# Two-layer trunk: latent attention, gated FFNs, gated linear recurrence, RMS norms

A Trainium2 kernel in Tile, and a series of changes to it. Each change is traced through the code, then its result is given.

The kernel keeps the residual stream `hall` in SBUF as 16 blocks of [128, 272] and streams the weight blocks of `specs` through the six-buffer tag "raw". The Scalar engine rounds each weight block to a high F32R part in "wh" and the Vector engine writes the remainder in "wl", so that `mm3` forms each product from three matmuls, or from two where `both` joins the high and low inputs. `done(i)` drops its handle on one weight block and issues the split and load of later ones. The attention loop runs over 16 heads with scores, softmax, transposes and value products one or two steps behind the projections; feed-forward blocks and the recurrence follow once `att.close()` has freed `apool`. Semaphores come from the tile framework, and `tc.manual_schedule()` leaves each engine's instructions in the printed order, so every slot has to be freed by work that does not stand behind its next writer.

## The inputs

The reference program's inputs, by name, type and shape:

~~~text
x: float32 [1, 256, 2048]
meta_tokens: float32 [16, 2048]
norm_mix: float32 [2, 2048]
norm_ffn: float32 [2, 2048]
norm_final: float32 [2048]
mla_w_in: float32 [1, 2048, 1088]
mla_q_norm: float32 [1, 512]
mla_kv_norm: float32 [1, 512]
mla_w_uq: float32 [1, 512, 3072]
mla_w_ukv: float32 [1, 512, 4096]
mla_w_o: float32 [1, 2048, 2048]
lru_w_in: float32 [1, 2048, 4096]
lru_conv_w: float32 [1, 4, 2048]
lru_conv_b: float32 [1, 2048]
lru_w_gate_a: float32 [1, 16, 128, 128]
lru_b_gate_a: float32 [1, 16, 128]
lru_w_gate_x: float32 [1, 16, 128, 128]
lru_b_gate_x: float32 [1, 16, 128]
lru_lambda: float32 [1, 2048]
lru_w_o: float32 [1, 2048, 2048]
ffn_w_gu: float32 [2, 2048, 11264]
ffn_w_down: float32 [2, 5632, 2048]
~~~

## The kernel

This version passes the check below.

~~~python
from contextlib import ExitStack
import numpy as np
import concourse.bass as bass
import concourse.tile as tile
from concourse import mybir
from concourse._compat import with_exitstack
F32 = mybir.dt.float32
F32R = mybir.dt.float32r
AF = mybir.ActivationFunctionType
ALU = mybir.AluOpType
P = 128
D = 2048
KD = D // P
SEQ = 256
META = 16
T = SEQ + META
CHUNK = 64
HEADS = 16
LORA = 512
KL = LORA // P
NOPE = 128
ROPE = 64
VH = 128
DFF = 5632
NF = DFF // P
CONV_W = 4
EPS = 1e-6
NEG = -1e30
SCALE = (NOPE + ROPE) ** -0.5
LRU_C = 8.0
FGROUPS = [(0, 16), (16, 32), (32, 44)]
LRU_GROUP = 4
QA, QB, QC = 0, META, META + 2 * CHUNK
VEC = {}
_n = 0
for _name, _w in [("gm0", KD), ("gf0", KD), ("gm1", KD), ("gf1", KD), ("gfin", KD),
                  ("qn", KL), ("kvn", KL), ("cw", CONV_W * KD), ("cb", KD),
                  ("ba", KD), ("bx", KD), ("lam", KD)]:
    VEC[_name] = _n
    _n += _w
NVEC = _n
CST = {}
_n = 0
for _name, _w in [("id", P), ("km", 2)]:
    CST[_name] = (_n, _n + _w)
    _n += _w
NCST = _n
RAW_BUFS = 6
W_BUFS = 6
@with_exitstack
def trunk(ctx: ExitStack, tc: tile.TileContext, a: dict):
    nc = tc.nc
    ctx.enter_context(tc.manual_schedule())
    cpool = ctx.enter_context(tc.tile_pool(name="cpool", bufs=1))
    xpool = ctx.enter_context(tc.tile_pool(name="xpool", bufs=1))
    wpool = ctx.enter_context(tc.tile_pool(name="wpool", bufs=3))
    tmp = ctx.enter_context(tc.tile_pool(name="tmp", bufs=2))
    ps_acc = ctx.enter_context(tc.tile_pool(name="ps_acc", bufs=4, space=bass.MemoryType.PSUM))
    vec = cpool.tile([P, NVEC], F32, name="vec")
    cst = cpool.tile([P, NCST], F32, name="cst")
    ones = cpool.tile([P, P], F32, name="ones")
    nc.gpsimd.memset(ones, 1.0)
    def v(name, i=0, n=1):
        c = VEC[name] + i
        return vec[:, c:c + n]
    def c(name):
        lo, hi = CST[name]
        return cst[:, lo:hi]
    ident = c("id")
    specs = []
    def add(ap, idx, cuts=None):
        base = len(specs)
        for i in idx:
            n = ap.shape[2]
            cc = cuts or (0, n // 2, n)
            for lo, hi in zip(cc, cc[1:]):
                specs.append((ap[i][:, lo:hi], hi - lo))
        return base
    b_win = add(a["w_in"], range(2 * KL + 1))
    b_att = len(specs)
    for j in range(HEADS // 2):
        add(a["w_att"], [j], [P * KL * x for x in (0, 2, 4, 5, 7)])
    b_wo = add(a["w_o"], range(KD))
    def add_ffn(l):
        gb, db = [], []
        for g, (f0, f1) in enumerate(FGROUPS):
            gb.append(add(a["w_gu"], range((l * NF + f0) * 2, (l * NF + f1) * 2)))
            db.append(add(a[f"w_dn{g}"], range(l * KD, (l + 1) * KD)))
        return gb, db
    ffn0 = add_ffn(0)
    b_xb, b_yb = {}, {}
    for n0 in range(0, KD, LRU_GROUP):
        for e, d in enumerate((b_xb, b_yb)):
            for n in range(n0, n0 + LRU_GROUP):
                d[n] = add(a["w_lin"], [2 * n + e])
    b_lo = add(a["w_lo"], range(KD))
    ffn1 = add_ffn(1)
    RAW, W, GATE = {}, {}, {}
    def tt(name, tag=None, bufs=None, n=T, dt=F32, pool=None):
        return (pool or tmp).tile([P, n], dt, tag=tag or name, name=name, bufs=bufs)
    def split(src, xh, xl):
        nc.scalar.copy(xh, src)
        nc.vector.tensor_tensor(xl, src, xh.bitcast(F32), op=ALU.subtract)
    def split_x(src, g, x, lo=0):
        xh, xl = x[0], x[1]
        nc.scalar.activation(xh[:, lo:], src[:, lo:], AF.Copy, scale=g)
        nc.vector.scalar_tensor_tensor(xl[:, lo:], src[:, lo:], g, xh[:, lo:].bitcast(F32),
                                       op0=ALU.mult, op1=ALU.subtract)
    def load(i):
        if i < len(specs):
            ap, n = specs[i]
            RAW[i] = wpool.tile([P, n], F32, tag="raw", name=f"raw{i}", bufs=RAW_BUFS)
            nc.sync.dma_start(out=RAW[i], in_=ap)
    def split_hi(i):
        if i < len(specs):
            W[i] = [wpool.tile([P, specs[i][1]], F32R, tag="wh", name=f"wh{i}", bufs=W_BUFS), None]
            nc.scalar.copy(W[i][0], RAW[i])
    def split_lo(i):
        if i < len(specs):
            wl = W[i][1] = wpool.tile([P, specs[i][1]], F32R, tag="wl", name=f"wl{i}", bufs=W_BUFS)
            nc.vector.tensor_tensor(wl, RAW.pop(i), W[i][0].bitcast(F32), op=ALU.subtract)
    def done(i):
        W.pop(i)
        split_hi(i + W_BUFS)
        split_lo(i + W_BUFS - 1)
        load(i + W_BUFS - 1 + RAW_BUFS)
    def mm3(ps, w, off, xs, ks, first, last, t0=0, both=False):
        wh, wl = w
        for j, k in enumerate(ks):
            x = xs[k]
            lo = (off + j) * P
            if both:
                nc.tensor.matmul(ps, lhsT=wh[:, lo:lo + P], rhs=x.both[:, :, t0:T], start=(k == first), stop=False)
                nc.tensor.matmul(ps[:, :T - t0], lhsT=wl[:, lo:lo + P], rhs=x[0][:, t0:T], start=False,
                                 stop=(k == last))
                continue
            xh, xl = x[0][:, t0:T], x[1][:, t0:T]
            nc.tensor.matmul(ps, lhsT=wh[:, lo:lo + P], rhs=xh, start=(k == first), stop=False)
            nc.tensor.matmul(ps, lhsT=wh[:, lo:lo + P], rhs=xl, start=False, stop=False)
            nc.tensor.matmul(ps, lhsT=wl[:, lo:lo + P], rhs=xh, start=False, stop=(k == last))
    def product(ps, i, xs, nk, t0=0, both=False, between=None):
        out = ps if both else ps[:, :T - t0]
        mm3(out, W[i], 0, xs, range(nk // 2), 0, nk - 1, t0, both)
        done(i)
        if between is not None:
            between()
        mm3(out, W[i + 1], 0, xs, range(nk // 2, nk), 0, nk - 1, t0, both)
    def acc_tile(name):
        return ps_acc.tile([P, 512], F32, tag="acc", name=name)
    class SumSq:
        def __init__(self, name, lo=0):
            self.name, self.lo = name, lo
            self.parts = {}
            self.n = 0
        def add(self, src, e=0):
            lo = self.lo
            square = nc.scalar.square
            if e == 2:
                square = lambda o, i: nc.gpsimd.tensor_tensor(o, i, i, op=ALU.mult)
            if e not in self.parts:
                acc = tt(f"ss{e}_{self.name}", tag="ssacc", bufs=2)
                self.parts[e] = acc[:, lo:]
                square(self.parts[e], src[:, lo:])
            else:
                sq = tt("sq", bufs=2)
                square(sq[:, lo:], src[:, lo:])
                eng = nc.vector if e == 1 else nc.gpsimd
                eng.tensor_tensor(self.parts[e], self.parts[e], sq[:, lo:], op=ALU.add)
            self.n += 1
        def newton(self, var, y, q):
            nc.vector.reciprocal(q, var)
            nc.scalar.activation(y, q, AF.Sqrt)
            nc.vector.tensor_tensor(q, y, y, op=ALU.mult)
            nc.vector.tensor_tensor(q, q, var, op=ALU.mult)
            nc.vector.tensor_scalar(q, q, -0.5, 1.5, op0=ALU.mult, op1=ALU.add)
        def variance(self, out, ps):
            nc.vector.tensor_scalar(out, ps, 1.0 / (self.n * P), EPS, op0=ALU.mult, op1=ALU.add)
        def rstd(self, out, pool, tag):
            lo = self.lo
            ps = pool.tile([P, 512], F32, tag=tag, name=f"ssps_{self.name}")
            accs = list(self.parts.values())
            for i, acc in enumerate(accs):
                nc.tensor.matmul(ps[:, lo:T], lhsT=ones, rhs=acc, start=(i == 0), stop=(i == len(accs) - 1))
            var, y, q = (tt(t, bufs=1)[:, lo:] for t in ("var", "rsy", "rsq"))
            self.variance(var, ps[:, lo:T])
            self.newton(var, y, q)
            nc.vector.tensor_tensor(out[:, lo:], y, q, op=ALU.mult)
        def rstd_soon(self, out, pool, tag):
            lo = self.lo
            NQ = -(-(T - lo) // P)
            NQ += (T - lo) % NQ != 0
            n = (T - lo) // NQ
            ps = pool.tile([P, 512], F32, tag=tag, name=f"ssps_{self.name}")
            accs = list(self.parts.values())
            for j in range(NQ):
                for i, acc in enumerate(accs):
                    nc.tensor.matmul(ps[:n, T + j:T + j + 1], lhsT=acc[:, j * n:(j + 1) * n], rhs=ones[:, 0:1],
                                     start=(i == 0), stop=(i == len(accs) - 1))
            var, y, q = (tt(t, n=4, bufs=1)[:n, :NQ] for t in ("vars", "rsys", "rsqs"))
            self.variance(var, ps[:n, T:T + NQ])
            self.newton(var, y, q)
            nc.vector.tensor_tensor(y, y, q, op=ALU.mult)
            diag = tt("diag", bufs=1)[:n, :NQ * n].rearrange("p (j t) -> p j t", j=NQ)
            nc.vector.tensor_tensor(diag, ident[:n, None, :n].broadcast_to([n, NQ, n]),
                                    y[:, :, None].broadcast_to([n, NQ, n]), op=ALU.mult)
            def end():
                nc.tensor.matmul(ps[:, lo:T], lhsT=ones[:n], rhs=diag, start=True, stop=True)
                nc.scalar.copy(out[:, lo:], ps[:, lo:T])
                return ps[:, lo:T]
            return end
    class Pair:
        def __init__(self, pool, name, tag=None, bufs=None):
            self.both = pool.tile([P, 2, T], F32R, name=name, tag=tag or name, bufs=bufs)
        def __getitem__(self, i):
            return self.both[:, i, :]
    def total(ps):
        low = tt("low", n=SEQ, bufs=2)
        nc.scalar.copy(low, ps[:, SEQ:2 * SEQ])
        return low, ps[:, :SEQ]
    hall = xpool.tile([P, KD, T], F32, name="hall")
    h = [hall[:, k, :] for k in range(KD)]
    X = [Pair(xpool, f"x{k}") for k in range(KD)]
    Y = [Pair(xpool, f"y{k}") for k in range(2 * KL)]
    rstd = xpool.tile([P, T], F32, name="rstd")
    half = KD // 2
    M0 = 3
    for i in range(2 * M0):
        RAW[i] = wpool.tile([P, half * P], F32, tag="raw", name=f"raw{i}", bufs=RAW_BUFS)
        W[i] = [wpool.tile([P, half * P], F32R, tag=t, name=f"{t}{i}", bufs=W_BUFS) for t in ("wh", "wl")]
    nc.sync.dma_start(out=vec, in_=a["vec"])
    parts = [(0, 1), (1, 3), (3, 5), (5, 8), (8, 12), (12, 16)]
    for k0, k1 in parts:
        i, b = divmod(k0, half)
        sl = slice(b * P, (b + k1 - k0) * P)
        nc.sync.dma_start(out=hall[:, k0:k1, :], in_=a["hT"][:, k0:k1, :])
        for j in range(i, 2 * M0, 2):
            nc.sync.dma_start(out=RAW[j][:, sl], in_=specs[j][0][:, sl])
    for i in range(2 * M0, RAW_BUFS):
        load(i)
    nc.sync.dma_start(out=cst, in_=a["cst"])
    warm = acc_tile("warm")
    for i in range(8):
        nc.tensor.matmul(warm[:, :P], lhsT=ones, rhs=ones, start=True, stop=True)
    ss = SumSq("n0")
    LATE = (3, 6, 9, 11, 13, 15)
    first = [acc_tile(f"win{m}") for m in range(M0)]
    for k0, k1 in parts:
        i, b = divmod(k0, half)
        sl = slice(b * P, (b + k1 - k0) * P)
        split(RAW[i][:, sl], W[i][0][:, sl], W[i][1][:, sl])
        for k in range(k0, k1):
            split_x(h[k], v("gm0", k), X[k])
            if k not in LATE:
                ss.add(h[k], 2)
        for j in range(i + 2, 2 * M0, 2):
            split(RAW[j][:, sl], W[j][0][:, sl], W[j][1][:, sl])
        for m in range(M0):
            mm3(first[m][:, :T], W[i + 2 * m], b, X, range(k0, k1), 0, KD - 1)
    for i in range(W_BUFS):
        RAW.pop(i)
        load(i + RAW_BUFS)
    def refill(i):
        W.pop(i)
        split_hi(i + W_BUFS)
        if i:
            split_lo(i + W_BUFS - 1)
            load(i + W_BUFS - 1 + RAW_BUFS)
    refill(0)
    refill(1)
    for k in LATE:
        ss.add(h[k], 1)
    nc.vector.tensor_tensor(ss.parts[2], ss.parts[2], ss.parts.pop(1), op=ALU.add)
    refill(2)
    att = ctx.enter_context(ExitStack())
    apool = att.enter_context(tc.tile_pool(name="apool", bufs=1))
    ps_s = att.enter_context(tc.tile_pool(name="ps_s", bufs=2, space=bass.MemoryType.PSUM))
    CQ, CK = Y[:KL], Y[KL:]
    cst2 = apool.tile([P, 2, T], F32, name="cst2")
    nc.sync.dma_start(out=cst2, in_=a["rope"])
    rstd_q = apool.tile([P, T], F32, name="rstd_q")
    rstd_k = apool.tile([P, T], F32, name="rstd_k")
    cosq = apool.tile([P, T], F32, name="cosq")
    sinq = apool.tile([P, T], F32, name="sinq")
    kr = [apool.tile([P, T], F32, name=f"kr{i}") for i in range(2)]
    krh = apool.tile([P, T], F32R, name="krh")
    krl = [apool.tile([P, T], F32R, name=f"krl{i}") for i in range(2)]
    NST = 3
    mxs = [apool.tile([P, 3], F32, name=f"mxs{i}") for i in range(NST)]
    sms = [apool.tile([P, 3], F32, name=f"sms{i}") for i in range(NST)]
    for t in mxs + sms:
        nc.gpsimd.memset(t, 1.0)
    def rope(ps, cs, sn, out):
        sw = tt("sw", bufs=2, pool=apool)
        nc.scalar.copy(sw[0:64], ps[64:128, :T])
        nc.scalar.copy(sw[64:128], ps[0:64, :T])
        nc.vector.tensor_tensor(out, ps[:, :T], cs, op=ALU.mult)
        nc.gpsimd.tensor_tensor(sw, sw, sn, op=ALU.mult)
        nc.gpsimd.tensor_tensor(out, out, sw, op=ALU.add)
    krs = []
    ssc = {"q": SumSq("cq"), "k": SumSq("ck")}
    def win_out(m, ps):
        cc = tt(f"cc{m}", tag="v", bufs=3, pool=apool)
        nc.vector.tensor_tensor(cc, ps[:, :T], rstd, op=ALU.mult)
        return cc
    def win_split(m, cc):
        which = "q" if m < KL else "k"
        split_x(cc, v("qn" if which == "q" else "kvn", m % KL), Y[m])
        ssc[which].add(cc)
    def win_rope(ps):
        cosk, sink = (tt(t, tag=t[-1], bufs=2, pool=apool) for t in ("cosq", "sink"))
        nc.gpsimd.tensor_tensor(cosk, cst2[:, 0, :], rstd, op=ALU.mult)
        nc.gpsimd.tensor_tensor(sink, cst2[:, 1, :], rstd, op=ALU.mult)
        krf = tt("krf", tag="qr", bufs=2, pool=apool)
        rope(ps, cosk, sink, krf)
        krs.append(krf)
    first.append(acc_tile(f"win{M0}"))
    b = b_win + 2 * M0
    mm3(first[M0][:, :T], W[b], 0, X, range(half), 0, KD - 1)
    end = ss.rstd_soon(rstd, ps_s, "s")
    refill(3)
    mm3(first[M0][:, :T], W[b + 1], 0, X, range(half, KD - 2), 0, KD - 1)
    end()
    mm3(first[M0][:, :T], W[b + 1], half - 2, X, range(KD - 2, KD), 0, KD - 1)
    ccs = [win_out(m, first[m]) for m in range(M0)]
    for m in range(M0 + 1):
        win_split(m, ccs[m])
        if m == 0:
            ccs.append(win_out(M0, first[M0]))
        if m < 2:
            refill(4 + m)
    done(b)
    done(b + 1)
    for m in range(M0 + 1, 2 * KL + 1):
        ps = acc_tile(f"win{m}")
        b = b_win + 2 * m
        product(ps, b, X, KD)
        if m == 2 * KL:
            end = ssc["k"].rstd_soon(rstd_k, ps_s, "s")
            win_rope(ps)
        else:
            win_split(m, win_out(m, ps))
        done(b + 1)
        if m == KL + 1:
            ssc["q"].rstd(rstd_q, ps_s, "s")
            nc.gpsimd.tensor_tensor(cosq, cst2[:, 0, :], rstd_q, op=ALU.mult)
            nc.gpsimd.tensor_tensor(sinq, cst2[:, 1, :], rstd_q, op=ALU.mult)
    qT, qrT, kT, vT, probs = {}, {}, {}, {}, {}
    def project(hd, w, off, xs, rs, tag, bufs):
        ps = acc_tile(f"{tag}{hd}")
        mm3(ps[:, :T], w, off, xs, range(KL), 0, KL - 1)
        out = tt(f"{tag}{hd}", tag=tag, bufs=bufs, pool=apool)
        if tag == "qr":
            rope(ps, cosq, sinq, out)
        else:
            nc.vector.tensor_tensor(out, ps[:, :T], rs, op=ALU.mult)
        return out
    def two(src, tag, eng):
        n = src.shape[1]
        ids.append(tag)
        ab = [apool.tile([P, n], F32R, tag=f"{tag}{i}", name=f"{tag}{i}_{len(ids)}", bufs=2) for i in range(2)]
        nc.scalar.copy(ab[0], src)
        eng.tensor_tensor(ab[1], src, ab[0].bitcast(F32), op=ALU.subtract)
        return ab
    ids = []
    q2, k2, qr2 = {}, {}, {}
    def two_rope(j):
        src = qrT[j][:, QC:T]
        for e in range(2):
            t = apool.tile([P, T - QC], F32R, tag=f"qq{e}", name=f"qq{e}_{j}", bufs=2)
            nc.scalar.copy(t, src)
            for r in (0, 64):
                own, other = r + 32 * e, r + 32 * (1 - e)
                nc.vector.tensor_tensor(t[other:other + 32], src[own:own + 32], t[own:own + 32].bitcast(F32),
                                        op=ALU.subtract)
            qr2[2 * j + e] = t
    TILES = [(QA, QB), (QB, QC), (QC, T)]
    def scores(hd):
        j, e = divmod(hd, 2)
        ps = ps_s.tile([P, 512], F32, tag="s", name=f"s{hd}")
        out = []
        off = 0
        for q0, q1 in TILES[::-1]:
            rows, nk = q1 - q0, q1
            sc = ps[:rows, off:off + nk]
            off += nk
            out.append(sc)
            if q0 == QC:
                (qh, ql), (kh, kl), qq = q2.pop(hd), k2.pop(hd), qr2.pop(hd)
                prods = [(qh, kh), (qh, kl), (ql, kh), (qq, krh), (qq, krl[e])]
                for i, (l, r) in enumerate(prods):
                    nc.tensor.matmul(sc, lhsT=l, rhs=r, start=(i == 0), stop=(i == len(prods) - 1))
                continue
            nc.tensor.matmul(sc, lhsT=qT[hd][:, q0:q1], rhs=kT[hd][:, :nk], start=True, stop=False)
            nc.tensor.matmul(sc, lhsT=qrT[j][:, q0:q1], rhs=kr[e][:, :nk], start=False, stop=True)
        return out[::-1]
    def softmax_in(hd, sc):
        mx, sm = mxs[hd % NST], sms[hd % NST]
        pr = []
        for i in (2, 1, 0):
            rows, nk = sc[i].shape
            if i:
                blk = sc[i][:CHUNK, nk - CHUNK:nk]
                nc.vector.tensor_scalar(blk, blk, NEG, None, op0=ALU.add)
            nc.vector.reduce_max(mx[:rows, i:i + 1], sc[i], axis=mybir.AxisListType.X)
        nc.vector.tensor_scalar(mx, mx, -SCALE, None, op0=ALU.mult)
        for i in (2, 1, 0):
            rows, nk = sc[i].shape
            p = apool.tile([P, nk], F32, tag=f"p{i}", name=f"p{i}_{hd}", bufs=2)
            nc.scalar.activation(p[:rows], sc[i], AF.Exp, bias=mx[:rows, i:i + 1], scale=SCALE,
                                 accum_out=sm[:rows, i:i + 1])
            pr.append(p)
        probs[hd] = pr[::-1]
    def softmax_out(hd):
        sm = sms[hd % NST]
        nc.vector.reciprocal(sm, sm)
        for i, (q0, q1) in enumerate(TILES):
            rows = q1 - q0
            p = probs[hd][i]
            nc.vector.tensor_scalar(p[:rows], p[:rows], sm[:rows, i:i + 1], None, op0=ALU.mult)
    def transposes(hd):
        pa, pb, pc = probs.pop(hd)
        vv = vT.pop(hd)
        t1 = ps_s.tile([P, 512], F32, tag="t1", name=f"t1_{hd}", bufs=1)
        t2 = ps_s.tile([P, 512], F32, tag="t2", name=f"t2_{hd}", bufs=1)
        def tr(out, in_):
            n = in_.shape[0]
            nc.tensor.transpose(out, in_, ident[:n, :n])
        tr(t1[:, 0:128], vv[:, QB:QC])
        tr(t2[:, 0:128], vv[:, QC:T])
        tr(t2[:META, 128:256], vv[:, QA:QB])
        tr(t1[:, 128:256], pb[:, QB:QC])
        tr(t1[:, 256:384], pc[:, QB:QC])
        tr(t1[:, 384:512], pc[:, QC:T])
        tr(t2[:META, 256:384], pb[:, QA:QB])
        tr(t2[:META, 384:512], pc[:, QA:QB])
        ta = acc_tile(f"pv{hd}")
        tr(ta[:META, 384:384 + META], pa[:META, QA:QB])
        s1 = apool.tile([P, 512], F32, tag="s1", name=f"s1_{hd}", bufs=2)
        s2 = apool.tile([P, P], F32, tag="s2", name=f"s2_{hd}", bufs=2)
        s3 = apool.tile([META, P + T], F32, tag="s3", name=f"s3_{hd}", bufs=2)
        nc.scalar.copy(s3[:, 0:P], t2[:META, 128:256])
        nc.scalar.copy(s3[:, P + QB:P + T], t2[:META, 256:512])
        nc.scalar.copy(s2, t2[:, 0:128])
        nc.scalar.copy(s1, t1)
        nc.scalar.copy(s3[:, P:P + QB], ta[:META, 384:384 + META])
        return ta, s1, s2, s3
    def pv(hd, st):
        ps, s1, s2, s3 = st
        nc.tensor.matmul(ps[:, QA:T], lhsT=s3[:, 0:P], rhs=s3[:, P:P + T], start=True, stop=False)
        nc.tensor.matmul(ps[:, QB:T], lhsT=s1[:, 0:128], rhs=s1[:, 128:384], start=False, stop=False)
        nc.tensor.matmul(ps[:, QC:T], lhsT=s2, rhs=s1[:, 384:512], start=False, stop=True)
        split(ps[:, :T], X[hd][0], X[hd][1])
    for step in range(HEADS):
        j, e = divmod(step, 2)
        iq, ik = b_att + 4 * j + 2 * e, b_att + 4 * j + 2 * e + 1
        st = None
        if step >= 2:
            st = transposes(step - 2)
        if step >= 1:
            softmax_in(step - 1, scores(step - 1))
        qT[step] = project(step, W[iq], 0, CQ, rstd_q, "q", 2)
        q2[step] = two(qT[step][:, QC:T], "q2", nc.gpsimd)
        if step >= 1:
            softmax_out(step - 1)
        if e == 0:
            qrT[j] = project(j, W[iq], KL, CQ, None, "qr", 2)
        if step == 0:
            end()
            krf, rest = krs[0], tt("krr", tag="k", bufs=2, pool=apool)
            nc.scalar.copy(krh, krf)
            for i in range(2):
                nc.scalar.activation(kr[i], krf, AF.Copy, scale=c("km")[:, i:i + 1])
            nc.vector.tensor_tensor(rest, krf, krh.bitcast(F32), op=ALU.subtract)
            for i in range(2):
                nc.vector.tensor_scalar(krl[i], rest, c("km")[:, i:i + 1], None, op0=ALU.mult)
        done(iq)
        kT[step] = project(step, W[ik], 0, CK, rstd_k, "k", 2)
        k2[step] = two(kT[step], "k2", nc.vector)
        if e == 0:
            two_rope(j)
        if st is not None:
            pv(step - 2, st)
        vT[step] = project(step, W[ik], KL, CK, rstd_k, "v", 3)
        done(ik)
    half = HEADS // 2
    st = transposes(HEADS - 2)
    softmax_in(HEADS - 1, scores(HEADS - 1))
    pend = [acc_tile(f"lr{b_wo}_{m}") for m in range(2)]
    def part(m, k0, k1):
        i = b_wo + 2 * m + k0 // half
        mm3(pend[m][:, :T], W[i], k0 % half, X, range(k0, k1), 0, HEADS - 1)
    part(0, 0, half)
    done(b_wo)
    softmax_out(HEADS - 1)
    pv(HEADS - 2, st)
    part(0, half, HEADS - 2)
    st = transposes(HEADS - 1)
    part(1, 0, half)
    pv(HEADS - 1, st)
    part(1, half, HEADS - 2)
    part(0, HEADS - 2, HEADS)
    part(1, HEADS - 2, HEADS)
    att.close()
    bpool = ctx.enter_context(tc.tile_pool(name="bpool", bufs=2))
    ps_x = ctx.enter_context(tc.tile_pool(name="ps_x", bufs=4, space=bass.MemoryType.PSUM))
    for k in range(2 * KL, KD):
        Y.append(Pair(bpool, f"y{k}", bufs=1))
    def linear_residual(base, xs, nk, gname, out, ss_, lo, pend=()):
        for m in range(KD):
            b = base + 2 * m
            if m < len(pend):
                ps, both = pend[m], False
            else:
                ps = acc_tile(f"lr{base}_{m}")
                both = lo > 0 and not (out is None and m == KD - 1)
                product(ps, b, xs, nk, lo, both)
            if both:
                low, high = total(ps)
                nc.gpsimd.tensor_tensor(h[m][:, lo:], low, h[m][:, lo:], op=ALU.add)
                nc.vector.tensor_tensor(h[m][:, lo:], high, h[m][:, lo:], op=ALU.add)
            else:
                nc.vector.tensor_tensor(h[m][:, lo:], ps[:, :T - lo], h[m][:, lo:], op=ALU.add)
            if out is not None:
                split_x(h[m], v(gname, m), out[m], lo=lo)
            if ss_ is not None:
                last = out is None and m == KD - 1
                ss_.add(h[m], 1 if last else 0)
                if out is None and not last:
                    nc.scalar.activation(h[m][:, lo:], h[m][:, lo:], AF.Copy, scale=v(gname, m))
            if m < len(pend):
                done(b if m else b + 1)
            if m >= len(pend) or m:
                done(b + 1)
    ss = SumSq("f0")
    linear_residual(b_wo, X, HEADS, "gf0", Y, ss, 0, pend)
    def ffn(bases, ss_, gnext, out, lo):
        gb, db = bases
        for g, (f0, f1) in enumerate(FGROUPS):
            for i in range(f1 - f0):
                b = gb[g] + 4 * i
                ps = acc_tile(f"g{b}")
                product(ps, b, Y, KD, lo, lo > 0)
                if g == 0 and i == 0:
                    ss_.rstd(rstd, ps_x, "gate")
                gs = tt("gs", tag="ys", bufs=4, pool=bpool)
                sl = tt("sl", tag="sg0", bufs=4, pool=bpool)
                if lo:
                    low, high = total(ps)
                    nc.vector.tensor_tensor(gs[:, lo:], high, low, op=ALU.add)
                    nc.gpsimd.tensor_tensor(gs[:, lo:], gs[:, lo:], rstd[:, lo:], op=ALU.mult)
                else:
                    nc.vector.tensor_tensor(gs, ps[:, :T], rstd, op=ALU.mult)
                nc.scalar.activation(sl[:, lo:], gs[:, lo:], AF.Silu)
                nc.gpsimd.tensor_tensor(sl[:, lo:], sl[:, lo:], rstd[:, lo:], op=ALU.mult)
                done(b + 1)
                ps = acc_tile(f"u{b}")
                product(ps, b + 2, Y, KD, lo, lo > 0)
                hid = tt("hid", tag="sg1", bufs=4, pool=bpool)
                if lo:
                    low, high = total(ps)
                    nc.vector.tensor_tensor(hid[:, lo:], high, low, op=ALU.add)
                    nc.vector.tensor_tensor(hid[:, lo:], hid[:, lo:], sl[:, lo:], op=ALU.mult)
                else:
                    nc.vector.tensor_tensor(hid, ps[:, :T], sl, op=ALU.mult)
                split(hid[:, lo:], X[i][0][:, lo:], X[i][1][:, lo:])
                done(b + 3)
            last = g == len(FGROUPS) - 1
            nss = SumSq(f"n{db[g]}", lo) if last else None
            linear_residual(db[g], X, f1 - f0, gnext if last else None, out if last else None, nss, lo)
        return nss
    c8 = cpool.tile([P, KD], F32, name="c8")
    nc8 = cpool.tile([P, KD], F32, name="nc8")
    def decay_rates():
        z = tt("z", n=KD, bufs=1)
        e1 = tt("e1", n=KD, bufs=1)
        e2 = tt("e2", n=KD, bufs=1)
        sp = tt("sp", n=KD, bufs=1)
        nc.vector.tensor_scalar(z, v("lam", 0, KD), -1.0, None, op0=ALU.mult)
        nc.scalar.activation(e1, z, AF.Abs)
        nc.scalar.activation(e1, e1, AF.Exp, scale=-1.0)
        nc.vector.tensor_scalar(e2, e1, 2.0, None, op0=ALU.add)
        nc.vector.reciprocal(e2, e2)
        nc.vector.tensor_tensor(e1, e1, e2, op=ALU.mult)
        nc.vector.tensor_tensor(e2, e1, e1, op=ALU.mult)
        NT = 9
        nc.vector.tensor_scalar(sp, e2, 1.0 / (2 * NT + 1), 1.0 / (2 * NT - 1), op0=ALU.mult, op1=ALU.add)
        for i in range(NT - 2, -1, -1):
            nc.vector.tensor_tensor(sp, sp, e2, op=ALU.mult)
            nc.vector.tensor_scalar(sp, sp, 1.0 / (2 * i + 1), None, op0=ALU.add)
        nc.vector.tensor_tensor(sp, sp, e1, op=ALU.mult)
        nc.vector.tensor_scalar(z, z, 0.0, None, op0=ALU.max)
        nc.vector.scalar_tensor_tensor(sp, sp, 2.0, z, op0=ALU.mult, op1=ALU.add)
        nc.vector.tensor_scalar(c8, sp, LRU_C, None, op0=ALU.mult)
        nc.vector.tensor_scalar(nc8, sp, -LRU_C, None, op0=ALU.mult)
    decay_rates()
    ss = ffn(ffn0, ss, "gm1", Y, 0)
    LO = META
    xcs, xsp, sig, yss, a2 = {}, {}, {}, {}, {}
    pads = [bpool.tile([P, T + CONV_W - 1], F32, name=f"pad{i}", bufs=1) for i in range(2)]
    for t in pads:
        nc.gpsimd.memset(t[:, :CONV_W - 1], 0.0)
    def conv(n, ps):
        xb = pads[n % 2]
        nc.vector.tensor_tensor(xb[:, CONV_W - 1:], ps[:, :T], rstd, op=ALU.mult)
        xc = tt(f"xc{n}", tag="xc", bufs=4, pool=bpool)
        nc.scalar.activation(xc, xb[:, CONV_W - 1:], AF.Identity, scale=v("cw", (CONV_W - 1) * KD + n),
                             bias=v("cb", n))
        for i in range(CONV_W - 1):
            nc.vector.scalar_tensor_tensor(xc, xb[:, i:i + T], v("cw", i * KD + n), xc, op0=ALU.mult, op1=ALU.add)
        xcs[n] = xc
    def gate_load(n):
        if n < KD:
            RAW["gate", n] = wpool.tile([P, 2 * P], F32, tag="gr", name=f"gr{n}", bufs=3)
            nc.sync.dma_start(out=RAW["gate", n], in_=a["w_gate"][n])
    def gate_split(n):
        GATE[n] = [wpool.tile([P, 2 * P], F32R, tag=t, name=f"{t}{n}", bufs=2) for t in ("gh", "gl")]
        split(RAW.pop(("gate", n)), *GATE[n])
    def conv_split(n):
        xsp[n] = [tt(f"{t}{n}", tag=t, dt=F32R, pool=bpool) for t in ("xch", "xcl")]
        split(xcs[n], *xsp[n])
    def gates(n):
        (xch, xcl), (gh, gl) = xsp.pop(n), GATE.pop(n)
        out = []
        for e, bname in enumerate(("ba", "bx")):
            ps = ps_x.tile([P, 512], F32, tag="gate", name=f"gate{n}_{e}")
            lo = e * P
            nc.tensor.matmul(ps[:, :T], lhsT=gh[:, lo:lo + P], rhs=xch, start=True, stop=False)
            nc.tensor.matmul(ps[:, :T], lhsT=gh[:, lo:lo + P], rhs=xcl, start=False, stop=False)
            nc.tensor.matmul(ps[:, :T], lhsT=gl[:, lo:lo + P], rhs=xch, start=False, stop=True)
            s = tt(f"sg{e}_{n}", tag=f"sg{e}", bufs=4, pool=bpool)
            nc.scalar.activation(s, ps[:, :T], AF.Sigmoid, bias=v(bname, n))
            out.append(s)
        nc.gpsimd.tensor_tensor(out[1], out[1], xcs[n], op=ALU.mult)
        sig[n] = out
    def tanhs(ns):
        for n in ns:
            nc.scalar.activation(xcs[n], sig[n][0], AF.Tanh, scale=c8[:, n:n + 1])
    def exps(ns):
        for n in ns:
            nc.scalar.activation(sig[n][0], sig[n][0], AF.Exp, scale=nc8[:, n:n + 1])
        for n in ns:
            a2[n] = tt(f"a2_{n}", tag="a2", bufs=4, pool=bpool)
            nc.gpsimd.tensor_tensor(a2[n], sig[n][0], sig[n][0], op=ALU.mult)
    def powers(ns):
        for n in ns:
            nc.vector.scalar_tensor_tensor(xcs[n], a2[n], 1.0, xcs[n], op0=ALU.add, op1=ALU.mult)
    def roots(ns):
        for n in ns:
            nc.scalar.activation(xcs[n], xcs[n], AF.Sqrt)
    def scans(ns):
        for n in ns:
            nc.vector.tensor_tensor(sig[n][1], xcs[n], sig[n][1], op=ALU.mult)
            nc.vector.tensor_tensor_scan(xcs[n], sig[n][0], sig[n][1], 0.0, op0=ALU.mult, op1=ALU.add)
    def merge(ns, eng):
        for n in ns:
            nc.scalar.activation(yss[n][:, LO:], yss[n][:, LO:], AF.Gelu_apprx_tanh)
            eng.tensor_tensor(yss[n][:, LO:], yss[n][:, LO:], xcs[n][:, LO:], op=ALU.mult)
    def out_split(ns):
        for n in ns:
            split(yss[n][:, LO:], X[n][0][:, LO:], X[n][1][:, LO:])
    ends = []
    gate_load(0)
    gate_load(1)
    for n0 in range(0, KD, LRU_GROUP):
        ns = range(n0, n0 + LRU_GROUP)
        for slot in range(2 * LRU_GROUP):
            n = n0 + slot % LRU_GROUP
            left = slot < LRU_GROUP
            ps = acc_tile(f"{'xb' if left else 'yb'}{n}")
            i = (b_xb if left else b_yb)[n]
            def between(slot=slot):
                if n0 + slot == 0:
                    ends.append(ss.rstd_soon(rstd, ps_x, "gate"))
                if 2 <= slot < 2 + LRU_GROUP:
                    gates(n0 + slot - 2)
                if slot == LRU_GROUP + 1:
                    tanhs(ns)
                if slot == LRU_GROUP + 2:
                    powers(ns)
                if slot == LRU_GROUP + 3:
                    scans(ns)
                    merge(ns[:-1], nc.gpsimd)
            both = not left and slot < 2 * LRU_GROUP - 1
            product(ps, i, Y, KD, 0 if left else LO, both, between)
            if 1 <= slot <= LRU_GROUP:
                conv_split(n - 1 if left else n0 + LRU_GROUP - 1)
            if n == 0 and left:
                ends.pop()()
            if left:
                conv(n, ps)
                gate_load(n + 2)
                gate_split(n)
            else:
                yss[n] = ys = tt(f"ys{n}", tag="ys", bufs=4, pool=bpool)
                if both:
                    low, high = total(ps)
                    nc.vector.tensor_tensor(ys[:, LO:], high, low, op=ALU.add)
                    nc.gpsimd.tensor_tensor(ys[:, LO:], ys[:, LO:], rstd[:, LO:], op=ALU.mult)
                else:
                    nc.vector.tensor_tensor(ys[:, LO:], ps[:, :SEQ], rstd[:, LO:], op=ALU.mult)
            if slot == LRU_GROUP + 1:
                exps(ns)
            if slot == LRU_GROUP + 2:
                roots(ns)
            if slot == LRU_GROUP + 3:
                out_split(ns[:-1])
                merge(ns[-1:], nc.vector)
                out_split(ns[-1:])
            done(i + 1)
    ss = SumSq("f1", LO)
    linear_residual(b_lo, X, KD, "gf1", Y, ss, LO)
    ss = ffn(ffn1, ss, "gfin", None, LO)
    scale = ss.rstd_soon(rstd, ps_x, "gate")()
    m = KD - 1
    nc.scalar.activation(h[m][:, LO:], h[m][:, LO:], AF.Copy, scale=v("gfin", m))
    cuts = [0, 1, 3, 6, 9, 12, 16]
    for q, (k0, k1) in enumerate(zip(cuts, cuts[1:])):
        ot = wpool.tile([P, k1 - k0, SEQ], F32, tag="raw", name=f"ot{q}", bufs=RAW_BUFS)
        eng, r = (nc.vector, scale) if q != 4 else (nc.gpsimd, rstd[:, LO:])
        eng.tensor_tensor(ot, hall[:, k0:k1, LO:], r[:, None, :].broadcast_to([P, k1 - k0, SEQ]), op=ALU.mult)
        nc.sync.dma_start(out=a["out"][:, k0:k1, :], in_=ot)
def _tiles(w, cols):
    k = w.shape[0] // P
    w = w[:, cols] if cols is not None else w
    m = w.shape[1] // P
    return np.ascontiguousarray(w.reshape(k, P, m, P).transpose(2, 1, 0, 3).reshape(m, P, k * P))
def _cols(x):
    return x.reshape(-1, P).T
def _rope():
    pos = np.arange(T, dtype=np.float32)
    inv = (np.float32(10000.0) ** (-np.arange(0, ROPE, 2, dtype=np.float32) / np.float32(ROPE))).astype(np.float32)
    ang = (pos[None, :] * inv[:, None]).astype(np.float32)
    j = np.arange(P) % 32
    sign = np.where(np.arange(P) < 64, np.float32(-1), np.float32(1))
    return np.stack([np.cos(ang)[j], np.sin(ang)[j] * sign[:, None]], 1).astype(np.float32)
def _constants():
    cst = np.zeros((P, NCST), np.float32)
    cst[:, slice(*CST["id"])] = np.eye(P, dtype=np.float32)
    km = ((np.arange(P) // 32) % 2)
    lo, hi = CST["km"]
    cst[:, lo] = km == 0
    cst[:, lo + 1] = km == 1
    return cst
def _pack(i):
    hT = np.concatenate([i["meta_tokens"], i["x"][0]], 0).T.reshape(KD, P, T).transpose(1, 0, 2)
    vec = np.concatenate(
        [_cols(i["norm_mix"][0]), _cols(i["norm_ffn"][0]), _cols(i["norm_mix"][1]), _cols(i["norm_ffn"][1]),
         _cols(i["norm_final"]), _cols(i["mla_q_norm"][0]), _cols(i["mla_kv_norm"][0]),
         _cols(i["lru_conv_w"][0].reshape(-1)), _cols(i["lru_conv_b"][0]),
         _cols(i["lru_b_gate_a"][0].reshape(-1)), _cols(i["lru_b_gate_x"][0].reshape(-1)),
         _cols(i["lru_lambda"][0])], 1)
    kr = 2 * LORA + np.arange(ROPE)
    dup = np.concatenate([kr[:32], kr[:32], kr[32:], kr[32:]])
    win_cols = np.concatenate([np.arange(2 * LORA), dup])
    uq = []
    hw = NOPE + ROPE
    for j in range(HEADS // 2):
        a_, b_ = 2 * j * hw, (2 * j + 1) * hw
        ra, rb = a_ + NOPE + np.arange(ROPE), b_ + NOPE + np.arange(ROPE)
        uq += [a_ + np.arange(NOPE), np.concatenate([ra[:32], rb[:32], ra[32:], rb[32:]]), b_ + np.arange(NOPE)]
    uq = _tiles(i["mla_w_uq"][0], np.concatenate(uq)).reshape(HEADS // 2, 3, P, KL * P)
    ukv = _tiles(i["mla_w_ukv"][0], None).reshape(HEADS // 2, 4, P, KL * P)
    att = np.concatenate([uq[:, :2], ukv[:, :2], uq[:, 2:], ukv[:, 2:]], 1)
    att = att.transpose(0, 2, 1, 3).reshape(HEADS // 2, P, 7 * KL * P)
    ga = i["lru_w_gate_a"][0]
    gx = i["lru_w_gate_x"][0]
    gate = np.stack([ga, gx], 1).transpose(0, 2, 1, 3).reshape(KD, P, 2 * P)
    lin = i["lru_w_in"][0].reshape(D, 2, KD, P).transpose(0, 2, 1, 3).reshape(D, 2 * D)
    gu, dn = [], [[], [], []]
    for l in range(2):
        gu.append(_tiles(i["ffn_w_gu"][l].reshape(D, 2, NF, P).transpose(0, 2, 1, 3).reshape(D, 2 * DFF), None))
        for g, (f0, f1) in enumerate(FGROUPS):
            dn[g].append(_tiles(i["ffn_w_down"][l][f0 * P:f1 * P], None))
    out = {
        "hT": hT, "vec": vec, "cst": _constants(), "rope": _rope(),
        "w_in": _tiles(i["mla_w_in"][0], win_cols),
        "w_att": att,
        "w_o": _tiles(i["mla_w_o"][0], None),
        "w_gu": np.concatenate(gu), "w_lin": _tiles(lin, None), "w_gate": gate,
        "w_lo": _tiles(i["lru_w_o"][0], None),
    }
    for g in range(3):
        out[f"w_dn{g}"] = np.concatenate(dn[g])
    return {k: np.ascontiguousarray(x) for k, x in out.items()}
def kernel(**inputs):
    import concourse.bacc as bacc
    from concourse.bass_utils import run_bass_kernel_spmd
    nc = bacc.Bacc("TRN2", target_bir_lowering=False, num_devices=1)
    packed = _pack({k: np.asarray(x) for k, x in inputs.items()})
    arrays, aps = {}, {}
    for name, x in packed.items():
        arrays[f"in_{name}"] = x
        aps[name] = nc.dram_tensor(f"in_{name}", x.shape, mybir.dt.from_np(x.dtype), kind="ExternalInput").ap()
    aps["out"] = nc.dram_tensor("out_0", (P, KD, SEQ), F32, kind="ExternalOutput").ap()
    with tile.TileContext(nc) as tc:
        trunk(tc, aps)
    r = run_bass_kernel_spmd(nc, [arrays], core_ids=[0])
    got = np.asarray(r.results[0]["out_0"])
    return np.ascontiguousarray(got.transpose(2, 1, 0).reshape(1, SEQ, D))
~~~

## The check

Each version is built for the chip and then run in the instruction-level simulator with its race detector on. The run must end, and the outputs must be finite and agree with the reference within bounds. A version can fail by a data race (a PSUM bank conflict among them), a semaphore race, a deadlock, NaN or inf, wrong values, a read of memory that it has not written, or a refusal by the build. The simulator fills memory that was never written with NaN and refuses most reads of bytes that still belong to an earlier tile. Tile gives a tile its slot at its first write; tiles of one tag take their slots in the order in which the code first writes them, while other ready work may be reordered; a deadlock over slots is found when the kernel is built.

## Change 1, to the kernel above

~~~diff
--- before.py
+++ after.py
@@ -307,10 +307,10 @@
         split_x(cc, v("qn" if which == "q" else "kvn", m % KL), Y[m])
         ssc[which].add(cc)
     def win_rope(ps):
-        cosk, sink = (tt(t, tag=t[-1], bufs=2, pool=apool) for t in ("cosq", "sink"))
+        cosk, sink = tt("cosk", bufs=1, pool=apool), tt("sink", bufs=1, pool=apool)
         nc.gpsimd.tensor_tensor(cosk, cst2[:, 0, :], rstd, op=ALU.mult)
         nc.gpsimd.tensor_tensor(sink, cst2[:, 1, :], rstd, op=ALU.mult)
-        krf = tt("krf", tag="qr", bufs=2, pool=apool)
+        krf = tt("krf", bufs=1, pool=apool)
         rope(ps, cosk, sink, krf)
         krs.append(krf)
     first.append(acc_tile(f"win{M0}"))
~~~

The change gives `cosk`, `sink` and `krf` in `win_rope` tags of their own with one buffer each, instead of slots of the tags "q", "k" and "qr". Two things are to be checked: whether `apool` with three more [P, T] buffers fits in SBUF beside the other open pools, and whether `krf` keeps its bytes until `krh`, `kr` and `krr` have been computed from it.

The pools open beside `apool` hold, per partition, 2 KiB in `cpool`, 69.06 KiB in `xpool` (`hall` 17, `X` 34, `Y` 17, `rstd` 1.06), 79 KiB in `wpool` (18 buffers of 4 KiB and seven of 1 KiB) and 10.84 KiB in `tmp`: 160.9 KiB. The Trainium skill's page "SBUF — State Buffer" gives about 208 KiB usable, which leaves about 47 KiB. The tiles of `apool` sum to 43.31 KiB; three buffers of 272 × 4 = 1,088 B bring that to 46.5 KiB. It fits, and `bpool` opens only after `att.close()`.

`win_rope` is called once, at `m == 2 * KL`, so each new tag has a single tile. `krf` gets its last write from the add that ends `rope`. At step 0 it is read by `nc.scalar.copy(krh, krf)`, two `kr` activations and the subtraction into `rest`. No second tile asks for its slot, so its bytes stand.

In tag "k", `krr` and `kT[0]` take the two slots. `kT[1]` follows `krr`, whose last readers, the `krl` products, are issued at step 0.

Verdict: it passes the check.

Result: the version passed the check.

## Change 2, to the kernel above

~~~diff
--- before.py
+++ after.py
@@ -282,8 +282,6 @@
     cosq = apool.tile([P, T], F32, name="cosq")
     sinq = apool.tile([P, T], F32, name="sinq")
     kr = [apool.tile([P, T], F32, name=f"kr{i}") for i in range(2)]
-    krh = apool.tile([P, T], F32R, name="krh")
-    krl = [apool.tile([P, T], F32R, name=f"krl{i}") for i in range(2)]
     NST = 3
     mxs = [apool.tile([P, 3], F32, name=f"mxs{i}") for i in range(NST)]
     sms = [apool.tile([P, 3], F32, name=f"sms{i}") for i in range(NST)]
@@ -299,7 +297,7 @@
     krs = []
     ssc = {"q": SumSq("cq"), "k": SumSq("ck")}
     def win_out(m, ps):
-        cc = tt(f"cc{m}", tag="v", bufs=3, pool=apool)
+        cc = tt(f"cc{m}", tag="cc", bufs=4, pool=apool)
         nc.vector.tensor_tensor(cc, ps[:, :T], rstd, op=ALU.mult)
         return cc
     def win_split(m, cc):
@@ -321,11 +319,9 @@
     mm3(first[M0][:, :T], W[b + 1], 0, X, range(half, KD - 2), 0, KD - 1)
     end()
     mm3(first[M0][:, :T], W[b + 1], half - 2, X, range(KD - 2, KD), 0, KD - 1)
-    ccs = [win_out(m, first[m]) for m in range(M0)]
-    for m in range(M0 + 1):
-        win_split(m, ccs[m])
-        if m == 0:
-            ccs.append(win_out(M0, first[M0]))
+    ccs = [win_out(m, ps) for m, ps in enumerate(first)]
+    for m, cc in enumerate(ccs):
+        win_split(m, cc)
         if m < 2:
             refill(4 + m)
     done(b)
@@ -348,31 +344,13 @@
     def project(hd, w, off, xs, rs, tag, bufs):
         ps = acc_tile(f"{tag}{hd}")
         mm3(ps[:, :T], w, off, xs, range(KL), 0, KL - 1)
+        if tag == "qr":
+            out = tt(f"qr{hd}", tag=tag, bufs=bufs, pool=apool)
+            rope(ps, cosq, sinq, out)
+            return out
         out = tt(f"{tag}{hd}", tag=tag, bufs=bufs, pool=apool)
-        if tag == "qr":
-            rope(ps, cosq, sinq, out)
-        else:
-            nc.vector.tensor_tensor(out, ps[:, :T], rs, op=ALU.mult)
+        nc.vector.tensor_tensor(out, ps[:, :T], rs, op=ALU.mult)
         return out
-    def two(src, tag, eng):
-        n = src.shape[1]
-        ids.append(tag)
-        ab = [apool.tile([P, n], F32R, tag=f"{tag}{i}", name=f"{tag}{i}_{len(ids)}", bufs=2) for i in range(2)]
-        nc.scalar.copy(ab[0], src)
-        eng.tensor_tensor(ab[1], src, ab[0].bitcast(F32), op=ALU.subtract)
-        return ab
-    ids = []
-    q2, k2, qr2 = {}, {}, {}
-    def two_rope(j):
-        src = qrT[j][:, QC:T]
-        for e in range(2):
-            t = apool.tile([P, T - QC], F32R, tag=f"qq{e}", name=f"qq{e}_{j}", bufs=2)
-            nc.scalar.copy(t, src)
-            for r in (0, 64):
-                own, other = r + 32 * e, r + 32 * (1 - e)
-                nc.vector.tensor_tensor(t[other:other + 32], src[own:own + 32], t[own:own + 32].bitcast(F32),
-                                        op=ALU.subtract)
-            qr2[2 * j + e] = t
     TILES = [(QA, QB), (QB, QC), (QC, T)]
     def scores(hd):
         j, e = divmod(hd, 2)
@@ -383,15 +361,9 @@
             rows, nk = q1 - q0, q1
             sc = ps[:rows, off:off + nk]
             off += nk
-            out.append(sc)
-            if q0 == QC:
-                (qh, ql), (kh, kl), qq = q2.pop(hd), k2.pop(hd), qr2.pop(hd)
-                prods = [(qh, kh), (qh, kl), (ql, kh), (qq, krh), (qq, krl[e])]
-                for i, (l, r) in enumerate(prods):
-                    nc.tensor.matmul(sc, lhsT=l, rhs=r, start=(i == 0), stop=(i == len(prods) - 1))
-                continue
             nc.tensor.matmul(sc, lhsT=qT[hd][:, q0:q1], rhs=kT[hd][:, :nk], start=True, stop=False)
             nc.tensor.matmul(sc, lhsT=qrT[j][:, q0:q1], rhs=kr[e][:, :nk], start=False, stop=True)
+            out.append(sc)
         return out[::-1]
     def softmax_in(hd, sc):
         mx, sm = mxs[hd % NST], sms[hd % NST]
@@ -459,25 +431,16 @@
         if step >= 1:
             softmax_in(step - 1, scores(step - 1))
         qT[step] = project(step, W[iq], 0, CQ, rstd_q, "q", 2)
-        q2[step] = two(qT[step][:, QC:T], "q2", nc.gpsimd)
         if step >= 1:
             softmax_out(step - 1)
         if e == 0:
             qrT[j] = project(j, W[iq], KL, CQ, None, "qr", 2)
         if step == 0:
+            for i in range(2):
+                nc.scalar.activation(kr[i], krs[0], AF.Copy, scale=c("km")[:, i:i + 1])
             end()
-            krf, rest = krs[0], tt("krr", tag="k", bufs=2, pool=apool)
-            nc.scalar.copy(krh, krf)
-            for i in range(2):
-                nc.scalar.activation(kr[i], krf, AF.Copy, scale=c("km")[:, i:i + 1])
-            nc.vector.tensor_tensor(rest, krf, krh.bitcast(F32), op=ALU.subtract)
-            for i in range(2):
-                nc.vector.tensor_scalar(krl[i], rest, c("km")[:, i:i + 1], None, op0=ALU.mult)
         done(iq)
         kT[step] = project(step, W[ik], 0, CK, rstd_k, "k", 2)
-        k2[step] = two(kT[step], "k2", nc.vector)
-        if e == 0:
-            two_rope(j)
         if st is not None:
             pv(step - 2, st)
         vT[step] = project(step, W[ik], KL, CK, rstd_k, "v", 3)
~~~

The change computes all score tiles from plain F32 `qT`, `kT`, `qrT` and `kr`, drops the split operands, gives the `cc` tiles a four-buffer tag and makes `kr` before `end()`. Two things are to be checked: whether the two remaining products give the full scores of the `QC` tile, and whether four `win_out` calls ahead of any `win_split` each find a slot.

`_pack` orders the rotary query columns of a head pair as `ra[:32], rb[:32], ra[32:], rb[32:]`, and `dup` doubles the key halves the same way. Column e of `km` is 1 where `(p // 32) % 2 == e`, so `kr[e]` keeps the 64 rows of head e and zeros the others. The matmul of `qT` and `kT` sums 128 rows with `start=True`; that of `qrT[j]` and `kr[e]` adds the 64 rotary rows with `start=False`. This is the full score. The three tiles take 272 + 144 + 16 = 432 of the bank's 512 columns, and each group ends before the next starts.

`first` holds `M0 + 1` = 4 PSUM tiles, so the four `win_out` calls fill the four "cc" slots without waiting. For m = 4 to 7 the slots come from m = 0 to 3, whose readers in `win_split` are already issued.

The `kr` copies need only `krf` and `cst`, so they can precede `end()`. Per partition, `apool` loses 11,712 B of split operands and gains 4,352 B.

Verdict: it passes the check.

Result: the version passed the check.

## Change 3, on top of change 2

~~~diff
--- before.py
+++ after.py
@@ -305,10 +305,10 @@
         split_x(cc, v("qn" if which == "q" else "kvn", m % KL), Y[m])
         ssc[which].add(cc)
     def win_rope(ps):
-        cosk, sink = (tt(t, tag=t[-1], bufs=2, pool=apool) for t in ("cosq", "sink"))
+        cosk, sink = tt("cosk", bufs=1, pool=apool), tt("sink", bufs=1, pool=apool)
         nc.gpsimd.tensor_tensor(cosk, cst2[:, 0, :], rstd, op=ALU.mult)
         nc.gpsimd.tensor_tensor(sink, cst2[:, 1, :], rstd, op=ALU.mult)
-        krf = tt("krf", tag="qr", bufs=2, pool=apool)
+        krf = tt("krf", bufs=1, pool=apool)
         rope(ps, cosk, sink, krf)
         krs.append(krf)
     first.append(acc_tile(f"win{M0}"))
~~~

The change gives `cosk`, `sink` and `krf` in `win_rope` single-buffer tags of their own, so that "q", "k" and "qr" serve only the head projections. Two things are to be checked: whether `krf` stays intact until both `kr` copies have read it through `krs[0]`, and whether `apool` with the three added buffers fits in SBUF.

`win_rope` runs once, at `m == 2 * KL`. Its `rope` call finishes `krf` with `nc.gpsimd.tensor_tensor(out, out, sw, op=ALU.add)`, and `krs.append(krf)` keeps the handle. At step 0 the two activations `nc.scalar.activation(kr[i], krs[0], ...)` read it. No other tile uses the tag "krf", so nothing can take its slot before those reads, and `kr` gets the right bytes.

The head tiles now rotate alone. `qrT[2]`, at step 4, follows `qrT[0]`, last read by `scores(1)` at step 2. `qT[2]` and `kT[2]` follow `qT[0]` and `kT[0]`, read by `scores(0)` at step 1. Each wait points to earlier code.

In the version it starts from, `apool` holds 36,992 B per partition: `cst2` 2,176, six single [P, T] tiles 6,528, statistics 192, fifteen rotating [P, T] buffers 16,320, probabilities 3,456 and `s1` to `s3` 8,320. Three more buffers of 1,088 B make 40,256 B, or 39.3 KiB. With 160.9 KiB in the other open pools the total is 200.2 KiB, below the 208 KiB usable.

Verdict: it passes the check.

Result: the version passed the check.

## Change 4, on top of change 3

~~~diff
--- before.py
+++ after.py
@@ -297,7 +297,7 @@
     krs = []
     ssc = {"q": SumSq("cq"), "k": SumSq("ck")}
     def win_out(m, ps):
-        cc = tt(f"cc{m}", tag="cc", bufs=4, pool=apool)
+        cc = tt(f"cc{m}", tag="v", bufs=3, pool=apool)
         nc.vector.tensor_tensor(cc, ps[:, :T], rstd, op=ALU.mult)
         return cc
     def win_split(m, cc):
~~~

The change moves the `cc` tiles of `win_out` from the four-buffer tag "cc" to the tag "v" with three buffers, shared with `vT`. Two things are to be checked: whether every `cc` tile in the `ccs` list can get a slot without waiting on a `win_split` issued after it, and whether the last `cc` tiles release their "v" slots before the `vT` projections need them.

`first` has four entries, the `M0` = 3 early ones and the one appended for `M0`. The list `ccs = [win_out(m, ps) for m, ps in enumerate(first)]` therefore issues four Vector multiplications before any `win_split`. The tag "v" has `bufs=3`, so m = 0, 1 and 2 take every slot and the write for m = 3 waits for one.

The slot of m = 0 is released after its readers, which include `nc.vector.scalar_tensor_tensor` in `split_x`. That instruction is issued by `win_split(0, ...)`, behind the waiting multiplication on the same queue. The Trainium skill's page "PSUM — Partial Sum Buffer" states that the Vector queue is strict FIFO. The tiles of m = 1 and 2 have their Vector readers still further back, so the circle is closed. `refill(4)` is caught too: its `load(15)` needs the "raw" slot of block 9, whose reader `split_lo(9)` stands behind the same multiplication.

The second place has no circle of its own: m = 4 to 7 are each split directly after `win_out`, before `vT[0]`. The build stops at m = 3.

Verdict: it deadlocks.

Result: the version deadlocked.

~~~text
DeadlockException: Deadlock detected!
Tile cc3_549 (needed by I-550, InstTensorTensor from kernel.py::301) is waiting for a slot of tag 'v' of pool 'apool' (bufs=3); all of that tag's slots are held by cc0_543, cc1_545, cc2_547.
Tile raw15_559 (needed by I-560, InstDMACopy from kernel.py::113) is waiting for a slot of tag 'raw' of pool 'wpool' (bufs=6); all of that tag's slots are held by raw10_407, raw11_409, raw12_417, raw13_441, raw14_515, raw9_405.
If the tiles on a line above must be live at the same time, raise bufs= for their tag or give some of them another tag.
  line 758, in kernel: with tile.TileContext(nc) as tc:
~~~

## Change 5, to the kernel above

~~~diff
--- before.py
+++ after.py
@@ -354,12 +354,12 @@
         else:
             nc.vector.tensor_tensor(out, ps[:, :T], rs, op=ALU.mult)
         return out
-    def two(src, tag, eng):
+    def two(src, tag, bufs):
         n = src.shape[1]
         ids.append(tag)
-        ab = [apool.tile([P, n], F32R, tag=f"{tag}{i}", name=f"{tag}{i}_{len(ids)}", bufs=2) for i in range(2)]
+        ab = [apool.tile([P, n], F32R, tag=f"{tag}{i}", name=f"{tag}{i}_{len(ids)}", bufs=bufs) for i in range(2)]
         nc.scalar.copy(ab[0], src)
-        eng.tensor_tensor(ab[1], src, ab[0].bitcast(F32), op=ALU.subtract)
+        nc.gpsimd.tensor_tensor(ab[1], src, ab[0].bitcast(F32), op=ALU.subtract)
         return ab
     ids = []
     q2, k2, qr2 = {}, {}, {}
@@ -459,7 +459,7 @@
         if step >= 1:
             softmax_in(step - 1, scores(step - 1))
         qT[step] = project(step, W[iq], 0, CQ, rstd_q, "q", 2)
-        q2[step] = two(qT[step][:, QC:T], "q2", nc.gpsimd)
+        q2[step] = two(qT[step][:, QC:T], "q2", 2)
         if step >= 1:
             softmax_out(step - 1)
         if e == 0:
@@ -470,12 +470,12 @@
             nc.scalar.copy(krh, krf)
             for i in range(2):
                 nc.scalar.activation(kr[i], krf, AF.Copy, scale=c("km")[:, i:i + 1])
-            nc.vector.tensor_tensor(rest, krf, krh.bitcast(F32), op=ALU.subtract)
+            nc.gpsimd.tensor_tensor(rest, krf, krh.bitcast(F32), op=ALU.subtract)
             for i in range(2):
-                nc.vector.tensor_scalar(krl[i], rest, c("km")[:, i:i + 1], None, op0=ALU.mult)
+                nc.gpsimd.tensor_scalar(krl[i], rest, c("km")[:, i:i + 1], None, op0=ALU.mult)
         done(iq)
         kT[step] = project(step, W[ik], 0, CK, rstd_k, "k", 2)
-        k2[step] = two(kT[step], "k2", nc.vector)
+        k2[step] = two(kT[step], "k2", 2)
         if e == 0:
             two_rope(j)
         if st is not None:
~~~

The change moves the subtraction in `two` for `k2`, and the computation of `krr` and `krl`, from the Vector engine to GpSimd, and replaces the engine argument with a buffer count. Two things are to be checked: whether every operand of the moved instructions lies in memory that GpSimd can access, and whether the GpSimd queue order leaves the "k" and `k2` slots free of a circular wait.

In `two`, `src` is `kT[step]` and `ab` comes from `apool`, so all operands lie in SBUF. `krf`, `krh`, `rest` and `krl` are `apool` tiles too, and `c("km")` is two columns of `cst` in `cpool`. The Trainium skill's page "GPSIMD Engine Reference" denies this engine PSUM and gives it interfaces to SBUF. The projections' PSUM results are still read by Vector and Scalar, so every moved operand is reachable.

At step 0 the GpSimd order is: the `q2[0]` subtraction, the multiply and add of `rope` for `qrT[0]`, the subtraction into `rest`, two `krl` products, then the `k2[0]` subtraction. In tag "k", `sink` and `krr` take the two slots. `kT[0]` follows `sink`, read in `win_rope`; `kT[1]` follows `krr`, read by the `krl` products. Nothing ahead of those products waits on a `kT` tile.

`kT[2]` and `k2[2]`, at step 2, need `two` of step 0 and `scores(0)` of step 1, both already issued. The count passed as `bufs` is 2, so capacity is unchanged. Every wait points backward.

Verdict: it passes the check.

Result: the version passed the check.

## Change 6, to the kernel above

~~~diff
--- before.py
+++ after.py
@@ -383,15 +383,9 @@
             rows, nk = q1 - q0, q1
             sc = ps[:rows, off:off + nk]
             off += nk
-            out.append(sc)
-            if q0 == QC:
-                (qh, ql), (kh, kl), qq = q2.pop(hd), k2.pop(hd), qr2.pop(hd)
-                prods = [(qh, kh), (qh, kl), (ql, kh), (qq, krh), (qq, krl[e])]
-                for i, (l, r) in enumerate(prods):
-                    nc.tensor.matmul(sc, lhsT=l, rhs=r, start=(i == 0), stop=(i == len(prods) - 1))
-                continue
             nc.tensor.matmul(sc, lhsT=qT[hd][:, q0:q1], rhs=kT[hd][:, :nk], start=True, stop=False)
             nc.tensor.matmul(sc, lhsT=qrT[j][:, q0:q1], rhs=kr[e][:, :nk], start=False, stop=True)
+            out.append(sc)
         return out[::-1]
     def softmax_in(hd, sc):
         mx, sm = mxs[hd % NST], sms[hd % NST]
~~~

The change makes `scores` form the `QC` tile from `qT`, `kT`, `qrT` and `kr` like the other tiles, while `two` and `two_rope` still run. Two things are to be checked: whether the `q2`, `k2` and `qq` slots are released for later heads when `scores` no longer reads or pops them, and whether the two F32 products give the full score of that tile.

`q2` and `k2` have two buffers per part, and so do `qq0` and `qq1`. A slot is released after the last instruction that accesses its tile; a Python reference does not hold it, since `qT` and `kT` are never popped and still rotate through two slots over 16 heads. The last access to a `q2` or `k2` tile is now the subtraction in `two`, and to a `qq` tile the second subtraction in `two_rope`. Each stands a step or more ahead of the tile that reuses the slot. The slots are released, and the unread values harm nothing.

For `q0 == QC`, `rows` is 128 and `nk` is 272. The first matmul sums the 128 rows of `qT` and `kT` with `start=True`. The second, with `start=False`, adds `qrT[j]` against `kr[e]`, where `km` has kept the 64 rotary rows of head e and zeroed the other 64. Together they are the full score. `kT[hd]` and `kr[e]` have all 272 columns written, and the slice fills columns 0 to 271 of the bank.

Verdict: it passes the check.

Result: the version passed the check.

## Change 7, on top of change 5

~~~diff
--- before.py
+++ after.py
@@ -307,10 +307,10 @@
         split_x(cc, v("qn" if which == "q" else "kvn", m % KL), Y[m])
         ssc[which].add(cc)
     def win_rope(ps):
-        cosk, sink = (tt(t, tag=t[-1], bufs=2, pool=apool) for t in ("cosq", "sink"))
+        cosk, sink = tt("cosk", bufs=1, pool=apool), tt("sink", bufs=1, pool=apool)
         nc.gpsimd.tensor_tensor(cosk, cst2[:, 0, :], rstd, op=ALU.mult)
         nc.gpsimd.tensor_tensor(sink, cst2[:, 1, :], rstd, op=ALU.mult)
-        krf = tt("krf", tag="qr", bufs=2, pool=apool)
+        krf = tt("krf", bufs=1, pool=apool)
         rope(ps, cosk, sink, krf)
         krs.append(krf)
     first.append(acc_tile(f"win{M0}"))
~~~

The change gives `cosk`, `sink` and `krf` in `win_rope` single-buffer tags of their own instead of slots of "q", "k" and "qr". Two things are to be checked: whether `krr` and the `kT` tiles, now alone in tag "k", get their slots without a circular wait through the GpSimd queue, and whether `apool` with three more [P, T] buffers fits in SBUF.

At step 0, GpSimd receives the `q2[0]` subtraction, the multiply and add of `rope` for `qrT[0]`, the subtraction into `rest`, two `krl` products and the `k2[0]` subtraction. With `sink` gone from tag "k", `krr` and `kT[0]` take its two slots at once. `kT[1]`, written by Vector at step 1, waits for the `krl` products. These need `km` and `rest`, which is made from `krf` and `krh`, and nothing ahead of them in the queue reads a `kT` tile. The subtraction for `k2[1]`, which does need `kT[1]`, comes after them. `kT[2]` follows `kT[0]`, read by `two` at step 0 and by `scores(0)` at step 1. No wait points forward.

The tiles of `apool` in the version it starts from sum to 44,352 B per partition. Three buffers of 272 × 4 = 1,088 B make 47,616 B, or 46.5 KiB. `cpool` 2, `xpool` 69.06, `wpool` 79 and `tmp` 10.84 KiB leave about 47 KiB of the 208 KiB usable. The pool fits, with about half a KiB to spare.

Verdict: it passes the check.

Result: the version passed the check.

## Change 8, to the kernel above

~~~diff
--- before.py
+++ after.py
@@ -466,7 +466,7 @@
             qrT[j] = project(j, W[iq], KL, CQ, None, "qr", 2)
         if step == 0:
             end()
-            krf, rest = krs[0], tt("krr", tag="k", bufs=2, pool=apool)
+            krf, rest = krs[0], tt("krr", tag="qr", bufs=2, pool=apool)
             nc.scalar.copy(krh, krf)
             for i in range(2):
                 nc.scalar.activation(kr[i], krf, AF.Copy, scale=c("km")[:, i:i + 1])
~~~

The change moves the tile `krr`, which holds the remainder of `krf` after `krh`, from the tag "k" to the two-buffer tag "qr". Two things are to be checked: whether a "qr" slot is free for the first write of `krr`, given the uses of `krf` and `qrT[0]`, and whether the `kT` tiles still get "k" slots in order after `sink`.

The tag "qr" has `bufs=2`. `win_rope` writes `krf` into one slot, and at step 0 `project(j, W[iq], KL, CQ, None, "qr", 2)` writes `qrT[0]` into the other, ahead of the block under `if step == 0`. `krr` is the third tile. Its first write is `nc.vector.tensor_tensor(rest, krf, krh.bitcast(F32), op=ALU.subtract)`.

That subtraction reads `krf`, so the slot of `krf` is released only after the instruction that waits for a slot. `qrT[0]` is no way out. `two_rope(0)` reads it later in step 0 with Vector subtractions behind the waiting one, and `scores(0)` and `scores(1)` read it at steps 1 and 2. Both slots stay held and the Vector queue stops. `done(iq)` with `iq` = 18 places `split_lo(23)` behind the stopped write, so block 23 keeps its "raw" slot and `load(29)` finds all six taken by blocks 23 to 28.

Tag "k" has no fault: `sink` and `kT[0]` fill it, and `kT[1]` follows `sink`, last read in `win_rope`. The circle at `krr` is met first.

Verdict: it deadlocks.

Result: the version deadlocked.

~~~text
DeadlockException: Deadlock detected!
Tile raw29_1023 (needed by I-1024, InstDMACopy from kernel.py::113) is waiting for a slot of tag 'raw' of pool 'wpool' (bufs=6); all of that tag's slots are held by raw23_775, raw24_812, raw25_843, raw26_880, raw27_911, raw28_969.
Tile krr_1012 (needed by I-1016, InstTensorTensor from kernel.py::473) is waiting for a slot of tag 'qr' of pool 'apool' (bufs=2); all of that tag's slots are held by krf_958, qr0_1003.
If the tiles on a line above must be live at the same time, raise bufs= for their tag or give some of them another tag.
  line 795, in kernel: with tile.TileContext(nc) as tc:
~~~
